# A change to a kernel

A Trainium2 kernel in raw Bass. Each change is traced through the code before it is run; then its result is given, and at the end why.

## The inputs

From the reference program:

~~~python
D_MODEL = 1024
BATCH = 1
SEQ = 512
DEPTH = 1
DEC_BATCH = 8
DEC_SEQ = 8
PAST_LEN = 2048
PAGE_SIZE = 128
MIX_W = D_MODEL
ATT_W = MIX_W // 2
SGU_W = MIX_W - ATT_W
N_ATT_HEADS = 8
D_V = ATT_W // N_ATT_HEADS
D_QK = D_V // 2
N_SGU_GROUPS = 8
SGU_GC = SGU_W // N_SGU_GROUPS
CHUNK = 128
IN_W = 3 * ATT_W + 2 * SGU_W
N_EXPERT_GROUPS = 4
EXPERTS_PER_GROUP = 4
N_EXPERTS = N_EXPERT_GROUPS * EXPERTS_PER_GROUP
TOP_K_IN_GROUP = 2
D_EXPERT = D_MODEL // 2
Q_BLOCK = 128
KV_PAGES_PER_STEP = 8
EPS = 1e-6
kernel_name = "hymba_diffattn_sgu_hmoe_step"
F32 = jnp.float32
_drawn_inputs = setup_inputs
def setup_inputs(seed: int = 0) -> dict:
    key = jax.random.key(seed)
    ks = iter(jax.random.split(key, 48))
    def nrm(shape, scale):
        return jax.random.normal(next(ks), shape, F32) * scale
    n_pages = PAST_LEN // PAGE_SIZE
    n_pool = (5 * DEC_BATCH * n_pages) // 4
    page_table = jax.random.permutation(next(ks), n_pool)[:DEC_BATCH * n_pages].reshape(DEC_BATCH, n_pages).astype(jnp.int32)
    L = DEPTH
    return {
        "x_prompt": nrm((BATCH, SEQ, D_MODEL), 1.0),
        "x_sample": nrm((DEC_BATCH, DEC_SEQ, D_MODEL), 1.0),
        "cache_k": nrm((L, n_pool, PAGE_SIZE, N_ATT_HEADS, 2 * D_QK), 1.0),
        "cache_v": nrm((L, n_pool, PAGE_SIZE, N_ATT_HEADS, D_V), 1.0),
        "page_table": page_table,
        "c_prompt": nrm((BATCH, D_MODEL), 1.0),
        "c_sample": nrm((DEC_BATCH, D_MODEL), 1.0),
        "w_ada": nrm((L, D_MODEL, 6 * D_MODEL), 0.5 * D_MODEL ** -0.5),
        "b_ada": nrm((L, 6 * D_MODEL), 0.02),
        "g_pre_mix": 1.0 + nrm((L, D_MODEL), 0.05),
        "g_post_mix": 1.0 + nrm((L, D_MODEL), 0.05),
        "g_pre_ffn": 1.0 + nrm((L, D_MODEL), 0.05),
        "g_post_ffn": 1.0 + nrm((L, D_MODEL), 0.05),
        "w_in": nrm((L, D_MODEL, IN_W), D_MODEL ** -0.5),
        "lam_q1": nrm((L, D_QK), 0.1),
        "lam_k1": nrm((L, D_QK), 0.1),
        "lam_q2": nrm((L, D_QK), 0.1),
        "lam_k2": nrm((L, D_QK), 0.1),
        "g_subln": 1.0 + nrm((L, D_V), 0.05),
        "sgu_ln_g": 1.0 + nrm((L, SGU_W), 0.05),
        "sgu_ln_b": nrm((L, SGU_W), 0.02),
        "sgu_ws": nrm((L, N_SGU_GROUPS, CHUNK, CHUNK), CHUNK ** -0.5),
        "sgu_bs": 1.0 + nrm((L, N_SGU_GROUPS, CHUNK), 0.02),
        "w_out": nrm((L, MIX_W, D_MODEL), MIX_W ** -0.5),
        "w_rg": nrm((L, D_MODEL, N_EXPERT_GROUPS), D_MODEL ** -0.5),
        "b_rg": nrm((L, N_EXPERT_GROUPS), 0.01),
        "w_re": nrm((L, D_MODEL, N_EXPERTS), D_MODEL ** -0.5),
        "b_re": nrm((L, N_EXPERTS), 0.01),
        "w_gate": nrm((L, N_EXPERTS, D_MODEL, D_EXPERT), D_MODEL ** -0.5),
        "w_up": nrm((L, N_EXPERTS, D_MODEL, D_EXPERT), D_MODEL ** -0.5),
        "w_down": nrm((L, N_EXPERTS, D_EXPERT, D_MODEL), D_EXPERT ** -0.5),
    }
def setup_inputs(seed=0):
    import zlib
    import numpy as np
    out = dict(_drawn_inputs(seed))
    spreads = {}
    factors = {'g_post_ffn': 4.085,
     'lam_q1': 3.72,
     'lam_k1': 4.334,
     'lam_q2': 3.919,
     'lam_k2': 3.804,
     'sgu_bs': 4.377,
     'b_re': 7.126}
    for name, (base, spread) in spreads.items():
        noise = np.random.default_rng([zlib.crc32(name.encode()), seed]).standard_normal(out[name].shape)
        drawn = base * np.exp(spread * noise) if base else spread * noise
        out[name] = __import__('jax').numpy.asarray(drawn.astype(out[name].dtype))
    for name, factor in factors.items():
        out[name] = (out[name] * factor).astype(out[name].dtype)
    return out
~~~

## The kernel

This version passes the check below. Parts that the changes do not touch are left out, as marked.

~~~python
import math
from contextlib import ExitStack
import numpy as np
import concourse.bass as bass
from concourse import mybir
ALU = mybir.AluOpType
ACT = mybir.ActivationFunctionType
F32 = mybir.dt.float32
I32 = mybir.dt.int32
AX = mybir.AxisListType.X
P = 128
D = 1024
KC = D // P
SEQ = 512
SB, ST, NS = 8, 8, 64
TOK = SEQ + NS
NT = 5
# ... lines 18 to 20 left out
H, DV, DQK = 8, 64, 32
HP = H // 2
NE, DE = 16, 512
FC = DE // P
EPS = 1e-6
LAM_INIT = 0.8 - 0.6 * math.exp(0.0)
BIG = 1e37
UNIT = 4096
# ... lines 29 to 31 left out
HALF = P // 2
# ... lines 33 to 44 left out
def rows(t):
    return P if t < 4 else NS
# ... lines 47 to 79 left out
    at, parts = {}, []
# ... lines 81 to 83 left out
        at[name] = (n, a.shape[1])
# ... lines 85 to 91 left out
class Layout:
    RING, X, HT, MP = 0, 6 * UNIT, 6 * UNIT + 5120, 6 * UNIT + 9728
    QKT, V, MIX, CST = MP + 4096, MP + 8704, MP + 11264, MP + 16384
# ... lines 95 to 97 left out
        self.ring = [sb[:, s * UNIT:(s + 1) * UNIT] for s in range(6)] + \
            [self.at(self.QKT + 512 + UNIT * i, UNIT) for i in range(2)]
        self.hT = self.at(self.HT, KC * TOK).rearrange("p (k t) -> p k t", k=KC)
        self.qT = self.at(self.QKT, HP * TOK).rearrange("p (h t) -> p h t", h=HP)
        self.kT = self.at(self.QKT + HP * TOK, HP * TOK).rearrange("p (h t) -> p h t", h=HP)
        self.v = self.at(self.V, NT * 512).rearrange("p (t n) -> p t n", t=NT)
        self.mix = self.at(self.MIX, NT * D).rearrange("p (t n) -> p t n", t=NT)
        self.n_small = 0
    def at(self, off, n, p0=0, p1=P):
        return self.sb[p0:p1, off:off + n]
    def cst(self, name, p1=P):
        off, n = self.where[name]
        return self.at(self.CST + off, n, 0, p1)
# ... lines 111 to 114 left out
def chain(eng, sem, start=0):
    count = [start]
    def link(ins):
        count[0] += 1
        ins.then_inc(sem, 1)
# ... lines 120 to 137 stand in the diff
    return sum(u[3] == STATIC[n][3] for u in STATIC[:n + 1])
STATIC_USES = [sum(u[3] == s for u in STATIC) for s in range(8)]
def expert_slot(e, kind):
# ... lines 141 to 146 stand in the diff
        self.nc, self.a, self.o, self.ctx, self.ncst = nc, a, o, ctx, ncst
        sb = ctx.enter_context(nc.sbuf_tensor("sb", [P, Layout.CST + ncst + 528], F32))
        self.PS = ctx.enter_context(nc.psum_tensor("ps", [P, 8, 512], F32))
        self.L = Layout(sb, self.PS, where, ncst)
        L = self.L
        self.ints = ctx.enter_context(nc.sbuf_tensor("ints", [P, 112], I32))
        self.ck, self.cv = (a[n].rearrange("l n (j r) h d -> (l n j) (r h d)", r=ROWKEYS)
                            for n in ("cache_k", "cache_v"))
        self.ring_full = [self.lasting(f"ring_full{s}") for s in range(8)]
# ... lines 156 to 159 left out
        self.ada_done, self.mod_sb, self.mod_out, self.pages_in = (
            self.lasting(n) for n in ("ada_done", "mod_sb", "mod_out", "pages_in"))
        self.staged = self.lasting("staged")
        self.mod_outs = self.lasting("mod_outs")
# ... lines 164 to 173 left out
        self.lam = L.at(L.take(136), 136)
        self.w_r = L.at(L.take(160), 160).rearrange("p (k n) -> p k n", k=KC)
        self.gsub = L.at(L.take(DV), DV)
# ... lines 177 to 180 left out
        self.weights = self.lam[:, 100:110].rearrange("p (t j) -> p t j", t=NT)
        self.x1 = L.at(L.X, NT * D).rearrange("p (t n) -> p t n", t=NT)
    def sem(self, name):
        self.passing.append(self.nc.alloc_semaphore(name=name))
        return self.passing[-1]
# ... lines 186 to 193 left out
    def condition(self, block):
        nc, a, L, PS = self.nc, self.a, self.L, self.PS
# ... lines 196 to 217 left out
        c0 = L.X + 2048 + 256
        scale, shift = (L.at(c0 + 72 * i, 72).rearrange("p (k c) -> p k c", k=KC) for i in range(2))
# ... lines 220 to 222 left out
        half = self.stats[:, 44:45]
# ... lines 224 to 260 left out
        def _(act):
# ... lines 262 to 282 left out
            for j in range(4):
                src = a["b_ada"].rearrange("a (r j n) -> a j r n", r=3, j=4)[:, j]
# ... lines 285 to 361 left out
        PS, L = self.PS, self.L
# ... lines 363 to 365 left out
        PS, L = self.PS, self.L
# ... lines 367 to 373 left out
        PS, L = self.PS, self.L
# ... lines 375 to 381 left out
        PS, L = self.PS, self.L
# ... lines 383 to 387 left out
    def load_unit(self, sp, unit):
        kind, r, j, slot = unit
        if kind == "ada":
            src = self.a["w_ada"][0].rearrange("(k p) n -> p k n", p=P)[:, 2 * j:2 * j + 2, 2048 * r:2048 * (r + 1)]
            dst = self.L.ring[slot].rearrange("p (k n) -> p k n", k=2)
        else:
            col = 512 * WIN_COL[WIN_ORDER[j]]
            src = self.a["w_in"][0, :, col:col + 512].rearrange("(k p) n -> p k n", p=P)
            dst = self.L.ring[slot].rearrange("p (k n) -> p k n", k=KC)
        sp.dma_start(dst, src).then_inc(self.ring_full[slot], 16)
    def ada_round(self, pe, r):
        bank, n = 7, ADA_SEQS if r else 32
# ... lines 400 to 419 left out
    def mod_store_samples(self, eng, r):
        eng.wait_ge(self.mod_sb, 4 * r + 1)
        for j in range(4):
            col = slice(512 * (4 * r + j), 512 * (4 * r + j + 1))
            eng.dma_start(self.mod[0:NS, col].rearrange("(b t) n -> b t n", t=ST),
                          self.modst[32 * j + 1:32 * j + 9, r, :].unsqueeze(1).to_broadcast([SB, ST, 512])
                          ).then_inc(self.mod_outs, 16)
    def project(self, block):
# ... lines 428 to 452 stand in the diff
        @block.sync
        def _(sp):
            for u in STATIC[6:]:
                before = [x for x in STATIC[:STATIC.index(u)] if x[3] == u[3]][-1]
                if before[0] == "win":
                    sp.wait_ge(grp_done, NT * (before[2] + 1))
                else:
                    sp.wait_ge(self.ada_done, before[1] + 1)
                self.load_unit(sp, u)
# ... lines 462 to 469 stand in the diff
            pool.dma_start(lng, a["sgu_ln_g"].partition_broadcast(P)).then_inc(ln_in, 16)
            pool.dma_start(lnb, a["sgu_ln_b"].partition_broadcast(P)).then_inc(ln_in, 16)
            for i, n in enumerate(("lam_q1", "lam_k1", "lam_q2", "lam_k2")):
                pool.dma_start(self.lam[:, 32 * i:32 * i + 32], a[n].partition_broadcast(P)).then_inc(lam_in, 16)
            pool.dma_start(self.gsub, a["g_subln"].partition_broadcast(P)).then_inc(lam_in, 16)
# ... lines 475 to 479 left out
            for t in range(NT):
# ... lines 481 to 483 left out
                pool.tensor_tensor(self.stats[0:n, 11:12], self.stats[0:n, 10:11], L.cst("half", n)[:, 0:1],
                                   ALU.pow).then_inc(rs_done, 1)
            pool.wait_ge(vs_ready, 4)
            pool.dma_start(o["sgu_prompt"][0, 0], E[(s0 + 3) % 4]).then_inc(vs_out, 16)
            pool.wait_ge(vs_ready, 5)
            pool.dma_start(o["sgu_sample"][0].rearrange("b t n -> (b t) n"), E[(s0 + 4) % 4][0:NS]).then_inc(vs_out, 16)
        @block.scalar
# ... lines 491 to 506 stand in the diff
                    if cb == "u":
                        act.wait_ge(u_done, tb + 1)
                    if cb == "k":
# ... lines 510 to 528 stand in the diff
        def _(dve):
            link = chain(dve, dchain)
            def post(m):
                c, t = groups[m]
                r, i = rows(t), posts_to(m) - 1
                dve.wait_ge(post_done, i + 1)
                if c == "s" and t == 4:
                    dve.wait_ge(self.w8_made, 2)
                bank = PS[:, 4 + i % 2, :]
                if c == "s":
                    bias = self.bsT if t < 4 else self.bs8
                    dve.tensor_tensor(L.mix[0:r, t, 512:].rearrange("p (g n) -> p g n", g=H),
# ... lines 541 to 548 stand in the diff
                e = E[n % 4][0:r]
                if t == 4:
                    dve.wait_ge(grp_done, n + 1)
                    link(dve.tensor_copy(half, PS[NS:P, n % 4, :]))
                    dve.tensor_tensor(PS[0:NS, n % 4, :], PS[0:NS, n % 4, :], half, ALU.add).then_inc(summed, 1)
                if c == "s":
# ... lines 555 to 559 left out
                    dve.bn_aggr(mv[0:r], self.stats[0:r, 0:6]).then_inc(bn_done, 1)
                    dve.wait_ge(rs_done, t + 1)
                    link(dve.tensor_scalar(e, e, mv[0:r, 0:1], self.stats[0:r, 11:12], ALU.subtract, ALU.mult))
                    link(dve.tensor_tensor(e, e, lng[0:r], ALU.mult))
                    dve.tensor_tensor(e, e, lnb[0:r], ALU.add).then_inc(vs_ready, 1)
                elif c == "u":
                    if t == 0:
                        post(n - 1)
# ... lines 568 to 574 stand in the diff
                                                  L.cst("pagerow").to_broadcast([P, 16]), ALU.mult, ALU.add))
                    link(dve.tensor_copy(self.ints[:, 64:80], self.row_f))
                    for h in range(H):
                        last = dve.tensor_scalar_mul(self.dist_bias[:, h, :], L.cst("dist"), -2.0 ** -(h + 1))
                    link(last)
                    dve.wait_ge(lam_in, 80)
                    for j in range(2):
                        last = dve.tensor_tensor_reduce(out=L.mix[:, j, 0:32], in0=lam[:, 64 * j:64 * j + 32],
                                                        in1=lam[:, 64 * j + 32:64 * j + 64], scale=1.0, scalar=0.0,
# ... lines 584 to 593 stand in the diff
                    self.mod_evac(dve, ADA_AFTER.index((c, t)) + 1)
                if n == s0 + 1:
                    self.spatial_weights_dve(dve)
                if n == s0 + 2:
# ... lines 598 to 604 stand in the diff
                c, t = groups[m]
                r, i = rows(t), posts_to(m) - 1
                if i >= 2:
                    pe.wait_ge(post_ev, i - 1)
                bank = PS[:, 4 + i % 2, :]
                if c == "s":
                    pe.wait_ge(vs_ready, t + 1)
# ... lines 612 to 625 left out
            for n, (c, t) in enumerate(groups):
                r = rows(t)
                slot = WIN[n // NT]
# ... lines 629 to 650 left out
                    self.spatial_rows_pe(pe)
                if n >= 3 and groups[n - 3][0] == "s":
                    post(n - 3)
                if n - 1 in posts and groups[n - 1][0] != "s":
# ... lines 655 to 661 stand in the diff
        pool.wait_ge(self.staged, k + 1)
        self.stand_apart(pool)
        pool.indirect_dma_start(self.L.ring[slot], None, cache,
                                bass.IndirectOffsetOnAxis(ap=index, axis=0)).then_inc(self.pages_full[slot], 16)
    def head_norm(self, dve, link, o, sq, ss, dst, r, need, give, k):
        heads = o.rearrange("p (h d) -> p h d", h=H)
        link(dve.tensor_tensor(sq, o, o, ALU.mult))
        dve.tensor_reduce(ss[0:r], sq.rearrange("p (h d) -> p h d", h=H), AX, ALU.add).then_inc(need, 1)
        dve.wait_ge(give, k)
        link(dve.tensor_tensor(heads, heads, ss[0:r].unsqueeze(2).to_broadcast([r, H, DV]), ALU.mult))
        return dve.tensor_tensor(dst.rearrange("p (h d) -> p h d", h=H), heads,
                                 self.gsub[0:r].unsqueeze(1).to_broadcast([r, H, DV]), ALU.mult)
    def power(self, pool, link, ss, n, r, scale, done):
# ... lines 675 to 705 stand in the diff
                cols = slice(512 * c, 512 * c + 512)
# ... lines 707 to 738 stand in the diff
                    act.wait_ge(t_done, m + 1)
                    if m >= 2:
                        act.wait_ge(pv_done, m - 1)
# ... lines 742 to 752 stand in the diff
                dve.wait_ge(exp_done, 2 * m + 2)
                link(dve.reciprocal(cf[:, q:q + 1], sums[:, q + 1:q + 2]))
# ... lines 755 to 769 stand in the diff
                    w, q = P * (i + 1), 2 * n
                    if n >= 3:
                        dve.wait_ge(t_done, n - 2)
# ... lines 773 to 803 stand in the diff
                    if m >= 2:
                        pe.wait_ge(at_done, m - 1)
                    for b in range(work[m][0] + 1):
# ... lines 807 to 821 stand in the diff
    def attend_sample(self, block):
        nc, a, L, PS = self.nc, self.a, self.L, self.PS
        names = ("k_tr", "kt_act", "kt_dve", "scores", "s_read", "q_st", "max", "exp", "coef", "pt", "at_act",
                 "at_dve", "pv", "o_hi", "o_lo", "o_ready", "past_in")
# ... lines 826 to 830 left out
        dchain, own_st, rs_done, o_own = (self.sem("d_" + n) for n in ("setup", "own_st", "reciprocal", "o_own"))
        n0 = L.X
        past = L.at(n0, PAST)
        S = [L.at(n0 + 2048 + 2112 * i, 2112) for i in range(2)]
        kt = [L.at(n0 + 6272 + 2048 * i, 2048).rearrange("p (h n) -> p h n", h=HP) for i in range(2)]
        at = L.at(n0 + 10368, 17 * NS).rearrange("p (g n) -> p g n", g=17)
        osb = L.at(n0 + 11456, 256, 0, NS)
# ... lines 838 to 844 left out
        mx, nm, sums, rs = self.stats[:, 0:5], self.stats[:, 8:10], self.stats[:, 10:12], self.stats[:, 12:14]
# ... lines 846 to 855 left out
        def _(sp):
            sp.wait_ge(k_tr, 16 * SB)
            for c in range(2):
                sp.dma_start(L.ring[W_OUT[c]].rearrange("p (k n) -> p k n", k=KC),
                             a["w_out"][0, :, 512 * c:512 * c + 512].rearrange("(p k) n -> p k n", k=KC)
                             ).then_inc(self.ring_full[W_OUT[c]], 16)
# ... lines 862 to 893 left out
        def _(act):
# ... lines 895 to 903 left out
            def step(b, par, keys, vals):
# ... lines 905 to 922 left out
                if keys:
                    act.wait_ge(m_ready, b + 1)
                    act.activation(S[par], S[par], ACT.Exp, bias=nm[:, par:par + 1],
                                   accum_out=sums[:, par:par + 1]).then_inc(exp_done, 1)
            looped(act, step)
        @block.vector
        def _(dve):
# ... lines 930 to 947 left out
            def bias_max(b, ch, par):
# ... lines 949 to 951 left out
                dve.tensor_tensor_reduce(out=S[par][:, 512 * ch:512 * ch + n],
                                         in0=PS[:, 4 + (par + ch) % 2, 0:n],
                                         in1=past[:, 512 * ch:512 * ch + n] if ch < 4 else own,
                                         scale=1.0, scalar=-3e38, op0=ALU.add, op1=ALU.max,
                                         accum_out=mx[:, ch:ch + 1]).then_inc(s_read, 1)
# ... lines 957 to 1011 left out
        def _(pe):
            def transposes(b, ch, par):
                slot = K_SLOT[par][ch // 2]
# ... lines 1015 to 1025 left out
            def scores(b, ch, par):
                bank = PS[:, 4 + (par + ch) % 2, :]
# ... lines 1028 to 1037 left out
            def weights(f, part, par):
# ... lines 1039 to 1054 left out
            def values(f):
# ... lines 1056 to 1060 left out
                for half in range(2):
                    slot = V_SLOT[half] if differs(f, SB - 1) else LAST_V_SLOT[half]
# ... lines 1063 to 1101 left out
        slot = expert_slot(e, kind)[0]
# ... lines 1103 to 1106 left out
        nc, a, L, PS = self.nc, self.a, self.L, self.PS
# ... lines 1108 to 1123 left out
        sq = L.at(L.QKT + 4096, 512, 0, NS)
        hv = [L.at(L.V + D * i, D) for i in range(2)]
        osb = L.at(L.V + 2048, 512, 0, NS)
# ... lines 1127 to 1156 left out
        self.slotf, self.chosen, self.part = slotf, take("chosen", 10), take("part", 10)
# ... lines 1158 to 1165 left out
        halves, summed = self.sem("e_halves"), self.sem("e_summed")
        half = L.at(L.V + 2048, 512, 0, NS)
# ... lines 1168 to 1179 left out
        def _(sp):
            sp.wait_ge(self.sample["pv"], SB)
            sp.wait_ge(mod_in, 16 * 5)
            for i in range(NT):
                sp.wait_ge(x_in[i], 16)
            for kind in range(3):
                self.load_expert(sp, 0, 0, kind)
            self.load_expert(sp, 1, 1, 0)
            sp.wait_ge(proj_done, 4)
            self.load_expert(sp, 1, 1, 1)
            self.load_expert(sp, 1, 1, 2)
        @block.gpsimd
        def _(pool):
            link = chain(pool, pchain)
            for i, t in enumerate(ORDER):
                n = rows(t)
                for s, ready, done in ((ss1, sq1, rs1), (ss2, sq2, rs2)):
                    pool.wait_ge(ready, i + 1)
                    self.power(pool, link, s[:, t:t + 1], 1, n, 1.0 / D, done)
                if i == 1:
                    pool.wait_ge(ss_ready, 1)
                    self.power(pool, link, ss8, H, NS, 1.0 / DV, ss_power)
# ... lines 1202 to 1518 left out
        L = self.L
# ... lines 1520 to 1533 left out
        act.activation(y, y, ACT.Copy, scale=self.weights[0:n, t, 0:1]).then_inc(self.scaled, 1)
# ... lines 1535 to 1540 left out
    def experts(self, block):
        nc, L, PS = self.nc, self.L, self.PS
        x_tr, xt_d = self.x_tr, self.xt_d
        (xt_a, g_done, u_done, sg_done, h_done, h_tr, ht_ev, d_done, y_a, y_d, ix_done) = (
            self.sem("f_" + n) for n in ("xt_a", "gate", "up", "silu", "h", "h_tr", "ht_ev", "down",
                                         "y_a", "y_d", "index"))
        xg_in = [self.sem("f_xg_in0"), self.sem("f_xg_in1")]
        y_out = [self.sem("f_y_out0"), self.sem("f_y_out1")]
        B = self.expert_buffers()
# ... lines 1550 to 1644 left out
                    act.activation(tile_of("hT", par, FC, n), bank(4, n), ACT.Copy).then_inc(ht_ev, 1)
# ... lines 1646 to 1715 left out
                        dve.tensor_scalar(self.diag[j], L.cst("ident", NS)[:, 0:NS], self.weights[0:NS, 4, j:j + 1], None,
                                          ALU.mult).then_inc(self.diag_made, 1)
# ... lines 1718 to 1779 left out
                hT = tile_of("hT", par, FC, n)
# ... lines 1781 to 1815 left out
    def later_tiles(self, block):
        nc, L, PS = self.nc, self.L, self.PS
# ... lines 1818 to 1820 left out
        B = self.expert_buffers()
        k3 = lambda x, k: x.rearrange("p (k t) -> p k t", k=k)
        xg, xT, sg, h, hT, y = (B[n][0] for n in ("xg", "xT", "sg", "h", "hT", "y"))
        y = B["xT"][1]
        w_in = [self.sem("g_w_in" + str(i)) for i in range(3)]
        slots = [L.ring[EXPERT[i]] for i in (4, 5, 6)]
# ... lines 1827 to 1844 left out
        def _(sp):
            def tile(j):
                e = sp.value_load(self.ints[0:1, bass.ds(48 + j, 1)], min_val=0, max_val=NE - 1)
                for kind, n in enumerate(("w_gate", "w_up", "w_down")):
                    sp.dma_start(slots[kind], self.a[n][0][bass.ds(e, 1)].rearrange(
                        "a (p k) n -> p (a k n)", k=FC if kind == 2 else KC)).then_inc(w_in[kind], 16)
                sp.wait_ge(y_ready, 2 * j + 2)
                sp.dma_start(self.y_more[bass.ds(j * P, P)], y).then_inc(y_out, 16)
            looped(sp, tile, ahead=lambda: sp.wait_ge(blank, 16))
# ... lines 1854 to 1877 left out
        def _(act):
            def tile(j):
                act.wait_ge(x_tr, j + 1)
                act.activation(xT[:, 0:512], PS[:, 2, :], ACT.Copy).then_inc(xt, 1)
                act.wait_ge(gate, j + 1)
                act.activation(sg, PS[:, 0, :], ACT.Silu).then_inc(silu, 1)
                act.wait_ge(h_tr, j + 1)
                act.activation(hT, PS[:, 4, :], ACT.Copy).then_inc(ht, 1)
                act.wait_ge(down, j + 1)
                act.activation(y[:, 0:512], PS[:, 5, :], ACT.Copy).then_inc(y_ready, 1)
            looped(act, tile, lambda: act.wait_ge(self.added, NT))
# ... lines 1889 to 1943 left out
        a, o, L, PS = self.a, self.o, self.L, self.PS
        sq, rs, out_done, stored, y_done, y_sum = (
            self.sem("h_" + n) for n in ("sq", "rs", "out", "stored", "y", "y_sum"))
# ... lines 1947 to 1976 left out
        def _(pool):
            link = chain(pool, self.sem("pool_chain_h"))
            for t in range(NT):
                pool.wait_ge(sq, t + 1)
                self.power(pool, link, self.rstd[:, t:t + 1], 1, rows(t), 1.0 / D, rs)
        @block.scalar
        def _(act):
            for t in range(NT):
                n = rows(t)
                if t == 1:
                    self.scale(act, EARLY)
                if t % 2:
                    act.wait_ge(y_sum, t // 2 + 1)
                else:
                    act.wait_ge(y_done, t + 1)
                act.activation(L.at(L.HT + D * t, D, 0, n), yb[t][1][0:n] if t % 2 else sums(t, n), ACT.Square,
                               accum_out=self.rstd[0:n, t:t + 1]).then_inc(sq, 1)
# ... lines 1994 to 2000 left out
            def finish(t):
                n = rows(t)
                y = yb[t][1 if t < 4 else 0][0:n]
                dve.wait_ge(rs, t + 1)
                if t % 2:
                    dve.wait_ge(y_sum, t // 2 + 1)
                link(dve.scalar_tensor_tensor(y, y if t % 2 else sums(t, n), self.rstd[0:n, t:t + 1], ga[t // 4][0:n],
                                              ALU.mult, ALU.mult))
                dve.tensor_tensor(y, y, self.x1[0:n, t, :], ALU.add).then_inc(out_done, 1)
# ... lines 2010 to 2018 left out
        def _(sp):
            for t in range(NT):
                sp.wait_ge(out_done, t + 1)
                sp.dma_start(y_o[t], yb[t][1 if t < 4 else 0][0:rows(t)]).then_inc(stored, 16)
            sp.wait_ge(stored, 16 * NT)
# ... lines 2024 to 2031 left out
    where, table, _ = constant_table()
# ... lines 2033 to 2049 left out
    _, table, past = constant_table()
# ... lines 2051 to 2058 left out
~~~

## The check

Each version is built for the chip and then run in the instruction-level simulator with its race detector on. The run must end, and the outputs must be finite and agree with the reference within bounds. A version can fail by a data race, a semaphore race, a deadlock, NaN or inf, wrong values, a read of memory that it has not written, or a refusal by the build. The simulator fills memory that was never written with NaN and refuses most reads of bytes that still belong to an earlier tile.

## Change 1, to the kernel above

~~~diff
--- before.py
+++ after.py
@@ -120,18 +120,21 @@
         eng.wait_ge(sem, count[0])
     link.count, link.sem = count, sem
     return link
-ADA = [[0, 1, 2, 3], [3, 4, 5, 0], [3, 4, 5, 0]]
-WIN = [4, 5, 0, 1, 2]
+ADA = [[0, 1, 2, 3], [1, 2, 3, 4], [1, 2, 3, 4]]
+WIN = [4, 5, 0, 5, 2]
 WIN_ORDER = ["k", "s", "u", "v", "q"]
 WIN_COL = {"q": 0, "k": 1, "v": 2, "u": 3, "s": 4}
-ADA_AFTER = [("v", 2), ("q", 2)]
+ADA_AFTER = [("s", 2), ("u", 1)]
+BESIDE = WIN_ORDER[3:]
 K_SLOT = [[0, 1], [2, 3]]
 V_SLOT = [4, 5]
 LAST_V_SLOT = K_SLOT[0]
 W_OUT = [2, 3]
 EXPERT = [4, 5, 0, 1, 2, 3, 6, 7]
-STATIC = [("ada", 0, j, s) for j, s in enumerate(ADA[0])] + [("win", 0, c, s) for c, s in enumerate(WIN)] + \
-         [("ada", r, j, s) for r in (1, 2) for j, s in enumerate(ADA[r])]
+STATIC = [("ada", 0, j, s) for j, s in enumerate(ADA[0])] + [("win", 0, c, s) for c, s in enumerate(WIN[:3])] + \
+         [("ada", r, j, s) for r in (1, 2) for j, s in enumerate(ADA[r])] + \
+         [("win", 0, 3 + c, s) for c, s in enumerate(WIN[3:])]
+ATTEND_SLOT = 3
 ADA_SEQS = 9
 def fills(kind, r, j):
     n = STATIC.index(next(u for u in STATIC if u[:3] == (kind, r, j)))
@@ -141,6 +144,14 @@
     q = 3 * e + kind
     slot = EXPERT[q % 8]
     return slot, STATIC_USES[slot] + (slot in W_OUT) + q // 8 + 1
+def group_at(c, t):
+    return 3 * NT + len(BESIDE) * t + (c == "v")
+def beside(n):
+    t, k = n // H + 1, n % H
+    if n >= 4 * H:
+        return []
+    return [[("q", t, 0), ("q", t, 1)], [("q", t, 2)], [("q", t, 3)], [("turn", t, 0)],
+            [("v", t, 0)], [("v", t, 1)], [("v", t, 2)], [("v", t, 3)]][k]
 class Program:
     def __init__(self, nc, a, o, where, ncst, ctx):
         self.passing = []
@@ -428,25 +439,25 @@
         nc, a, o, L, PS = self.nc, self.a, self.o, self.L, self.PS
         grp_done, evac_done, post_done, post_ev = (self.sem(n) for n in ("grp_done", "evac_done", "post_done",
                                                                          "post_evac"))
-        bn_done, rs_done, vs_ready, u_done, k_out, v_out, vs_out, ln_in = (
-            self.sem(n) for n in ("bn_done", "rs_done", "vs_ready", "u_done", "k_out", "v_out", "vs_out", "ln_in"))
+        bn_done, rs_done, vs_ready, u_done, k_out, vs_out, ln_in = (
+            self.sem(n) for n in ("bn_done", "rs_done", "vs_ready", "u_done", "k_out", "vs_out", "ln_in"))
         dchain, pchain = self.sem("dve_chain_b"), self.sem("pool_chain_b")
-        lam_in, lam_sum, lam_exp = (self.sem(n) for n in ("lam_in", "lam_sum", "lam_exp"))
-        self.grp_done, self.evac_done, self.post_ev, self.posts = grp_done, evac_done, post_ev, 3 * NT
-        summed = self.sem("summed")
-        half = L.mix[0:NS, 3, 0:512]
+        lam_in, lam_sum = self.sem("lam_in"), self.sem("lam_sum")
+        self.lam_sum = lam_sum
+        self.grp_done, self.evac_done, self.post_done, self.post_ev = grp_done, evac_done, post_done, post_ev
+        self.u_done = u_done
+        summed = self.summed = self.sem("summed")
+        half = self.half = L.mix[0:NS, 3, 0:512]
         lam = self.lam
         self.dist_bias = L.at(L.MP, 4096).rearrange("p (h n) -> p h n", h=H)
         k_outs = [k_out] + [self.sem(f"k_out{i}") for i in range(1, 4)]
-        E = [L.at(L.X + 512 * i, 512) for i in range(4)]
+        E = self.E = [L.at(L.X + 512 * i, 512) for i in range(4)]
         lng, lnb = L.at(L.V + 1536, 512), L.at(L.V + 2048, 512)
-        groups = [(c, t) for c in WIN_ORDER for t in range(NT)]
-        posts = [n for n, (c, t) in enumerate(groups) if c in "skq"]
+        groups = [(c, t) for c in WIN_ORDER[:3] for t in range(NT)]
+        posts = [n for n, (c, t) in enumerate(groups) if c in "sk"]
         mv = self.stats[:, 8:10]
         k_o = [o["k_prompt"][0, 0, t * P:(t + 1) * P].rearrange("t h d -> t (h d)") for t in range(4)] + \
             [o["k_sample"][0].rearrange("b t h d -> (b t) (h d)")]
-        v_o = [o["v_prompt"][0, 0, t * P:(t + 1) * P].rearrange("t h d -> t (h d)") for t in range(4)] + \
-            [o["v_sample"][0].rearrange("b t h d -> (b t) (h d)")]
         s0 = NT * WIN_ORDER.index("s")
         def posts_to(n):
             return sum(m <= n for m in posts)
@@ -462,8 +473,6 @@
             for r in (1, 2):
                 self.mod_store_prompt(sp, r)
                 self.mod_store_samples(sp, r)
-            sp.wait_ge(self.mod_out, 16 * 2)
-            sp.wait_ge(self.mod_outs, 16 * 8)
         @block.gpsimd
         def _(pool):
             link = chain(pool, pchain)
@@ -491,16 +500,13 @@
         def _(act):
             for n, (c, t) in enumerate(groups):
                 r = rows(t)
-                if c == "q" and t == 0:
-                    act.wait_ge(lam_sum, 1)
-                    act.activation(self.lam[:, 130:132], self.lam[:, 128:130], ACT.Exp).then_inc(lam_exp, 1)
                 act.wait_ge(grp_done, n + 1)
                 if t == 4:
                     act.wait_ge(summed, n // NT + 1)
                 src = PS[0:r, n % 4, :]
                 if n >= 4:
                     cb, tb = groups[n - 4]
-                    if cb in "skq":
+                    if cb in "sk":
                         act.wait_ge(post_done, posts_to(n - 4))
                     if cb == "s" and tb >= 3:
                         act.wait_ge(vs_out, 32)
@@ -510,19 +516,10 @@
                         act.wait_ge(k_outs[n % 4], 16 * sum(groups[m][0] == "k" for m in range(n % 4, n, 4)))
                 if c in "su":
                     act.activation(E[n % 4][0:r], src, ACT.Gelu_apprx_tanh).then_inc(evac_done, 1)
-                elif c == "v":
-                    if t == 0:
-                        act.wait_ge(post_done, posts_to(s0 + 4))
-                    act.activation(L.v[0:r, t, :], src, ACT.Copy).then_inc(evac_done, 1)
+                else:
+                    act.activation(E[n % 4][0:r], src, ACT.Copy).then_inc(evac_done, 1)
                     act.wait_ge(evac_done, n + 1)
-                    act.dma_start(v_o[t], L.v[0:r, t, :]).then_inc(v_out, 16)
-                else:
-                    act.activation(E[n % 4][0:r], src, ACT.Copy,
-                                   scale=DQK ** -0.5 if c == "q" else 1.0).then_inc(evac_done, 1)
-                    if c == "k":
-                        act.wait_ge(evac_done, n + 1)
-                        act.dma_start(k_o[t], E[n % 4][0:r]).then_inc(k_outs[n % 4], 16)
-            act.wait_ge(v_out, 16 * NT)
+                    act.dma_start(k_o[t], E[n % 4][0:r]).then_inc(k_outs[n % 4], 16)
             for i in range(4):
                 act.wait_ge(k_outs[i], 16 * sum(c == "k" and m % 4 == i for m, (c, _) in enumerate(groups)))
         @block.vector
@@ -541,8 +538,7 @@
                                       bank[0:r].rearrange("p (g n) -> p g n", g=H),
                                       bias[0:r].unsqueeze(2).to_broadcast([r, H, 64]), ALU.add).then_inc(post_ev, 1)
                 else:
-                    dst = L.kT if c == "k" else L.qT
-                    dve.tensor_copy(dst[:, :, t * P:t * P + r],
+                    dve.tensor_copy(L.kT[:, :, t * P:t * P + r],
                                     bank.rearrange("p (h t) -> p h t", h=HP)[:, :, 0:r]).then_inc(post_ev, 1)
             for n, (c, t) in enumerate(groups):
                 r = rows(t)
@@ -568,7 +564,7 @@
                         dve.wait_ge(post_ev, posts_to(n - 1))
                     dve.wait_ge(evac_done, n + 1)
                     dve.tensor_tensor(L.mix[0:r, t, 512:], e, L.mix[0:r, t, 512:], ALU.mult).then_inc(u_done, 1)
-                elif c == "v" and t == 0:
+                if (c, t) == ("u", 2):
                     dve.wait_ge(self.pages_in, 16 * NPAGE // 2)
                     link(dve.tensor_copy(self.row_f, self.ints[:, 64:80]))
                     link(dve.scalar_tensor_tensor(self.row_f, self.row_f, float(PAGEROWS),
@@ -584,10 +580,6 @@
                                                         op0=ALU.mult, op1=ALU.add, accum_out=lam[:, 128 + j:129 + j])
                     last.then_inc(lam_sum, 1)
                     link(dve.tensor_scalar_mul(self.gsub, self.gsub, 1.0 - LAM_INIT))
-                elif c == "q" and t == 1:
-                    dve.wait_ge(lam_exp, 1)
-                    link(dve.tensor_tensor(lam[:, 132:133], lam[:, 130:131], lam[:, 131:132], ALU.subtract))
-                    link(dve.tensor_scalar(lam[:, 133:134], lam[:, 132:133], -1.0, -LAM_INIT, ALU.mult, ALU.add))
                 if (c, t) in ADA_AFTER:
                     if ADA_AFTER.index((c, t)) == 0:
                         dve.wait_ge(self.g_in, 16 * 8)
@@ -598,7 +590,6 @@
                     self.spatial_rows_dve(dve)
                 if n - 1 in posts and not (c == "u" and t == 0):
                     post(n - 1)
-            post(len(groups) - 1)
         @block.tensor
         def _(pe):
             def post(m):
@@ -655,7 +646,6 @@
                     post(n - 1)
                 if (c, t) in ADA_AFTER:
                     self.ada_round(pe, ADA_AFTER.index((c, t)) + 1)
-            post(len(groups) - 1)
     def load_pages(self, pool, cache, b, half, slot, k):
         index = self.ints[:, 80 + slot:81 + slot]
         pool.tensor_copy(index, self.ints[:, bass.ds(64 + 2 * b + half, 1)]).then_inc(self.staged, 1)
@@ -675,31 +665,44 @@
         link(pool.tensor_scalar(ss[0:r], ss[0:r], scale, EPS, ALU.mult, ALU.add))
         pool.tensor_tensor(ss[0:r], ss[0:r], self.L.cst("half", r)[:, 0:n], ALU.pow).then_inc(done, 1)
     def attend_prompt(self, block):
-        nc, a, L, PS = self.nc, self.a, self.L, self.PS
-        (s_done, s_read, m_ready, exp_done, a_ready, t_done, at_done, pv_done, o_read, ss_ready, ss_power) = (
-            self.sem("c_" + n) for n in ("scores", "scores_read", "max", "exp", "weights", "transposed", "evacuated",
+        nc, a, o, L, PS = self.nc, self.a, self.o, self.L, self.PS
+        (s_done, s_read, exp_done, a_ready, t_done, at_done, pv_done, o_read, ss_ready, ss_power) = (
+            self.sem("c_" + n) for n in ("scores", "scores_read", "exp", "weights", "transposed", "evacuated",
                                          "pv", "o_read", "ss_ready", "ss_power"))
         dchain, pchain, zeroed = self.sem("dve_chain_c"), self.sem("pool_chain_c"), self.sem("c_zeroed")
-        n0 = L.X
-        pb = [[L.at(n0 + 4096 + 1024 * i + 512 * j, 512) for j in range(2)] for i in range(3)]
-        at = [L.at(n0 + 7168 + 512 * i, 512).rearrange("p (b q) -> p b q", b=4) for i in range(2)]
-        osb, sq = L.at(n0 + 8192, 512), L.at(n0 + 8704, 512)
+        squared, v_out, lam_exp = self.sem("c_squared"), self.sem("v_out"), self.sem("lam_exp")
+        grp_done, evac_done, post_done, post_ev = self.grp_done, self.evac_done, self.post_done, self.post_ev
+        n0 = L.X + 2048
+        osb, sq = L.at(n0, 512), L.at(n0 + 512, 512)
+        nm, sums, cf, r1 = (L.at(n0 + 1024 + 64 * i, 64) for i in range(4))
+        slot = L.ring[ATTEND_SLOT]
+        pb = [[slot[:, 1024 * i + 512 * j:1024 * i + 512 * j + 512] for j in range(2)] for i in range(3)]
+        at = [slot[:, 3072 + 512 * i:3584 + 512 * i].rearrange("p (b q) -> p b q", b=4) for i in range(2)]
         ss = self.stats[:, 16:24]
-        mx, nm, sums, cf, r1 = (L.at(n0 + 9216 + 64 * i, 64) for i in range(5))
-        qz = [L.at(n0 + 2048 * i, 2048).rearrange("p (h g q) -> p h g q", h=HP, g=4) for i in range(2)]
-        q_zero = self.sem("c_q_zero")
         lam = self.lam
         work = [(i, h) for i in range(4) for h in range(H)]
         N = len(work)
+        E = self.E
+        v_o = [o["v_prompt"][0, 0, t * P:(t + 1) * P].rearrange("t h d -> t (h d)") for t in range(4)] + \
+            [o["v_sample"][0].rearrange("b t h d -> (b t) (h d)")]
+        def bank_of(c, t):
+            return 6 if (c, t) == ("v", 0) else 7
+        @block.sync
+        def _(sp):
+            for t in range(NT):
+                sp.wait_ge(evac_done, group_at("v", t) + 1)
+                sp.dma_start(v_o[t], L.v[0:rows(t), t, :]).then_inc(v_out, 16)
+            sp.wait_ge(v_out, 16 * NT)
+            sp.wait_ge(self.mod_out, 16 * 2)
+            sp.wait_ge(self.mod_outs, 16 * 8)
         @block.gpsimd
         def _(pool):
             link = chain(pool, pchain)
+            pool.wait_ge(grp_done, 3 * NT)
+            self.load_pages(pool, self.ck, 0, 0, K_SLOT[0][0], 0)
             pool.wait_ge(self.ada_done, 3)
-            pool.wait_ge(self.grp_done, 5 * NT)
-            for k, (cache, b, slots) in enumerate(((self.ck, 0, K_SLOT[0]), (self.ck, 1, K_SLOT[1]),
-                                                   (self.cv, 0, V_SLOT))):
-                for half in range(2):
-                    self.load_pages(pool, cache, b, half, slots[half], 2 * k + half)
+            self.load_pages(pool, self.ck, 0, 1, K_SLOT[0][1], 1)
+            self.load_pages(pool, self.cv, 0, 0, V_SLOT[0], 2)
             link(pool.memset(L.mix[:, 4, 0:512], 0.0))
             unused = self.y_rows[FIXED * P:(LAST[0] + 1) * P].rearrange("(i q p) n -> p i q n", i=WIDE - 1, p=HALF)
             for c in range(2):
@@ -707,32 +710,48 @@
                 pool.dma_start(unused[:, :, 3, cols], L.mix[0:HALF, 4:5, 0:512].to_broadcast([HALF, WIDE - 1, 512])
                                ).then_inc(zeroed, 16)
                 pool.dma_start(unused[:, WIDE - 2, 2, cols], L.mix[0:HALF, 4, 0:512]).then_inc(zeroed, 16)
-            for i in range(4):
+            for i in range(3):
                 pool.wait_ge(ss_ready, i + 1)
                 self.power(pool, link, ss, H, P, 1.0 / DV, ss_power)
+            pool.wait_ge(grp_done, group_at("q", 4) + 1)
+            self.load_pages(pool, self.ck, 1, 0, K_SLOT[1][0], 3)
+            pool.wait_ge(grp_done, group_at("v", 4) + 1)
+            self.load_pages(pool, self.cv, 0, 1, V_SLOT[1], 4)
+            pool.wait_ge(pv_done, N)
+            self.load_pages(pool, self.ck, 1, 1, K_SLOT[1][1], 5)
+            pool.wait_ge(ss_ready, 4)
+            self.power(pool, link, ss, H, P, 1.0 / DV, ss_power)
             pool.wait_ge(zeroed, 64)
         @block.scalar
         def _(act):
-            def place_q(i):
-                if i >= 2:
-                    act.wait_ge(s_done, 2 * H * (i - 1))
-                for g in range(4):
-                    act.activation(qz[i % 2][:, :, g, :], L.qT[:, :, P * i:P * i + P], ACT.Copy,
-                                   scale=L.cst("group")[:, g:g + 1]).then_inc(q_zero, 1)
-            act.wait_ge(self.post_ev, self.posts)
-            act.wait_ge(self.mod_out, 16 * 2)
-            act.wait_ge(self.mod_outs, 16 * 8)
-            place_q(0)
+            def project(c, t):
+                r, src = rows(t), PS[0:rows(t), bank_of(c, t), :]
+                act.wait_ge(grp_done, group_at(c, t) + 1)
+                if t == 4:
+                    act.wait_ge(self.summed, 4 + (c == "v"))
+                if c == "q":
+                    if t == 0:
+                        act.wait_ge(self.u_done, NT)
+                    elif t >= 2:
+                        act.wait_ge(post_done, 2 * NT + t - 1)
+                    act.activation(E[t % 2][0:r], src, ACT.Copy, scale=DQK ** -0.5).then_inc(evac_done, 1)
+                else:
+                    if t == 0:
+                        act.wait_ge(post_done, 2 * NT)
+                    act.activation(L.v[0:r, t, :], src, ACT.Copy).then_inc(evac_done, 1)
+            act.wait_ge(self.lam_sum, 1)
+            act.activation(lam[:, 130:132], lam[:, 128:130], ACT.Exp).then_inc(lam_exp, 1)
+            act.wait_ge(self.ada_done, 3)
+            project("q", 0)
+            project("v", 0)
             for n in range(N + 2):
                 if n < N:
-                    act.wait_ge(m_ready, n + 1)
                     w = P * (work[n][0] + 1)
                     for j in range(2):
                         q = 2 * n + j
+                        act.wait_ge(s_read, q + 1)
                         act.activation(pb[n % 3][j][:, 0:w], pb[n % 3][j][:, 0:w], ACT.Exp, bias=nm[:, q:q + 1],
-                                       accum_out=sums[:, q:q + 1]).then_inc(exp_done, 1)
-                if n % H == 3 and n // H < 3:
-                    place_q(n // H + 1)
+                                       scale=-1.0, accum_out=sums[:, q:q + 1]).then_inc(exp_done, 1)
                 if n >= 2:
                     m = n - 2
                     i, h = work[m]
@@ -742,11 +761,21 @@
                     act.activation(at[m % 2][:, 0:i + 1, :],
                                    PS[:, 4 + m % 2, 0:P * (i + 1)].rearrange("p (b q) -> p b q", q=P),
                                    ACT.Copy).then_inc(at_done, 1)
+                for c, t, part in beside(n):
+                    if c != "turn" and part == 3:
+                        project(c, t)
         @block.vector
         def _(dve):
             link = chain(dve, dchain)
-            dve.wait_ge(self.mod_out, 16 * 2)
-            dve.wait_ge(self.mod_outs, 16 * 8)
+            def turned(t):
+                r = rows(t)
+                dve.wait_ge(post_done, 2 * NT + t + 1)
+                dve.tensor_copy(L.qT[:, :, t * P:t * P + r],
+                                PS[:, 7, :].rearrange("p (h t) -> p h t", h=HP)[:, :, 0:r]).then_inc(post_ev, 1)
+            def summed(c):
+                dve.wait_ge(grp_done, group_at(c, 4) + 1)
+                link(dve.tensor_copy(self.half, PS[NS:P, 7, :]))
+                dve.tensor_tensor(PS[0:NS, 7, :], PS[0:NS, 7, :], self.half, ALU.add).then_inc(self.summed, 1)
             def weights(m):
                 w, q = P * (work[m][0] + 1), 2 * m
                 p1, p2 = pb[m % 3][0][:, 0:w], pb[m % 3][1][:, 0:w]
@@ -755,15 +784,29 @@
                 link(dve.scalar_tensor_tensor(cf[:, q:q + 1], sums[:, q:q + 1], lam[:, 133:134], cf[:, q:q + 1],
                                               ALU.mult, ALU.mult))
                 dve.scalar_tensor_tensor(p1, p2, cf[:, q:q + 1], p1, ALU.mult, ALU.add).then_inc(a_ready, 1)
-            def finish(i):
+            heads = osb.rearrange("p (h d) -> p h d", h=H)
+            def taken(i):
                 dve.wait_ge(pv_done, H * (i + 1))
                 l1 = sums[:, 16 * i:16 * i + 16].rearrange("p (h j) -> p h j", j=2)[:, :, 0]
                 link(dve.reciprocal(r1[:, 0:H], l1))
-                dve.tensor_tensor(osb.rearrange("p (h d) -> p h d", h=H),
-                                  PS[:, 6 + i % 2, :].rearrange("p (h d) -> p h d", h=H),
+                dve.tensor_tensor(heads, PS[:, 6, :].rearrange("p (h d) -> p h d", h=H),
                                   r1[:, 0:H].unsqueeze(2).to_broadcast([P, H, DV]), ALU.mult).then_inc(o_read, 1)
+            def squares(i):
                 dve.wait_ge(o_read, i + 1)
-                self.head_norm(dve, link, osb, sq, ss, L.mix[:, i, 0:512], P, ss_ready, ss_power, i + 1)
+                dve.tensor_tensor(sq, osb, osb, ALU.mult).then_inc(squared, 1)
+                dve.wait_ge(squared, i + 1)
+                dve.tensor_reduce(ss, sq.rearrange("p (h d) -> p h d", h=H), AX, ALU.add).then_inc(ss_ready, 1)
+            def normed(i):
+                dve.wait_ge(ss_power, i + 1)
+                link(dve.tensor_tensor(heads, heads, ss.unsqueeze(2).to_broadcast([P, H, DV]), ALU.mult))
+                link(dve.tensor_tensor(L.mix[:, i, 0:512].rearrange("p (h d) -> p h d", h=H), heads,
+                                       self.gsub.unsqueeze(1).to_broadcast([P, H, DV]), ALU.mult))
+            dve.wait_ge(self.mod_sb, 9)
+            dve.wait_ge(self.ada_done, 3)
+            dve.wait_ge(lam_exp, 1)
+            link(dve.tensor_tensor(lam[:, 132:133], lam[:, 130:131], lam[:, 131:132], ALU.subtract))
+            link(dve.tensor_scalar(lam[:, 133:134], lam[:, 132:133], -1.0, -LAM_INIT, ALU.mult, ALU.add))
+            turned(0)
             for n in range(N + 1):
                 if n < N:
                     i, h = work[n]
@@ -773,31 +816,75 @@
                     for j in range(2):
                         dve.wait_ge(s_done, 2 * n + j + 1)
                         dve.tensor_tensor_reduce(out=pb[n % 3][j][:, 0:w], in0=PS[:, 2 * (n % 2) + j, 0:w],
-                                                 in1=self.dist_bias[:, h, 384 - P * i:512], scale=1.0, scalar=-3e38,
-                                                 op0=ALU.add, op1=ALU.max,
-                                                 accum_out=mx[:, q + j:q + j + 1]).then_inc(s_read, 1)
-                    dve.wait_ge(s_read, 2 * n + 2)
-                    dve.tensor_scalar_mul(nm[:, q:q + 2], mx[:, q:q + 2], -1.0).then_inc(m_ready, 1)
+                                                 in1=self.dist_bias[:, h, 384 - P * i:512], scale=-1.0, scalar=3e38,
+                                                 op0=ALU.add, op1=ALU.min,
+                                                 accum_out=nm[:, q + j:q + j + 1]).then_inc(s_read, 1)
                 if n >= 1:
                     weights(n - 1)
-                if n % H == 4 and n // H >= 1:
-                    finish(n // H - 1)
-            finish(3)
+                for c, t, part in beside(n):
+                    if c == "turn":
+                        turned(t)
+                    elif t == 4 and part == 3:
+                        summed(c)
+                if n < N and n >= H:
+                    if n % H == 2:
+                        taken(n // H - 1)
+                    if n % H == 3:
+                        squares(n // H - 1)
+                    if n % H == 4:
+                        normed(n // H - 1)
+            taken(3)
+            squares(3)
+            normed(3)
         @block.tensor
         def _(pe):
-            pe.wait_ge(self.evac_done, 5 * NT)
-            pe.wait_ge(self.post_ev, self.posts)
+            def product(c, t, part):
+                number = WIN_ORDER.index(c)
+                w = L.ring[WIN[number]].rearrange("p (k n) -> p k n", k=KC)
+                bank = bank_of(c, t)
+                if part == 0:
+                    if t == 0:
+                        pe.wait_ge(self.ring_full[WIN[number]], 16 * fills("win", 0, number))
+                    else:
+                        pe.wait_ge(post_ev, 2 * NT + t + (c == "v"))
+                    if c == "q" and t >= 2:
+                        pe.wait_ge(evac_done, group_at("v", t - 1) + 1)
+                if t < 4:
+                    for k in (2 * part, 2 * part + 1):
+                        last = pe.matmul(PS[:, bank, :], L.hT[:, k, t * P:t * P + P], w[:, k, :],
+                                         start=k == 0, stop=k == KC - 1)
+                else:
+                    for c0, k in ((0, part), (NS, part + KC // 2)):
+                        last = pe.matmul(PS[c0:c0 + NS, bank, :], L.hT[:, k, SEQ:TOK], w[:, k, :],
+                                         start=part == 0, stop=part == KC // 2 - 1)
+                if part == 3:
+                    last.then_inc(grp_done, 1)
+            def turn(t):
+                r = rows(t)
+                pe.wait_ge(evac_done, group_at("q", t) + 1)
+                for h in range(HP):
+                    last = pe.transpose(PS[:, 7, P * h:P * h + r], E[t % 2][0:r, P * h:P * h + P],
+                                        L.cst("ident", r)[:, 0:r])
+                last.then_inc(post_done, 1)
             pe.wait_ge(self.mod_sb, 9)
+            for part in range(4):
+                product("q", 0, part)
+            for part in range(4):
+                product("v", 0, part)
+            turn(0)
             for n in range(N + 3):
                 if n < N:
                     i, h = work[n]
+                    if n == 0:
+                        pe.wait_ge(evac_done, 3 * NT)
                     if n >= 2:
                         pe.wait_ge(s_read, 2 * (n - 1))
                     if h == 0:
-                        pe.wait_ge(q_zero, 4 * (i + 1))
+                        pe.wait_ge(post_ev, 2 * NT + i + 1)
                     for j in range(2):
-                        pe.matmul(PS[:, 2 * (n % 2) + j, 0:P * (i + 1)], qz[i % 2][:, h // 2, 2 * (h % 2) + j, :],
-                                  L.kT[:, h // 2, 0:P * (i + 1)], start=True, stop=True).then_inc(s_done, 1)
+                        r = 32 * (2 * (h % 2) + j)
+                        pe.matmul(PS[:, 2 * (n % 2) + j, 0:P * (i + 1)], L.qT[r:r + 32, h // 2, P * i:P * i + P],
+                                  L.kT[r:r + 32, h // 2, 0:P * (i + 1)], start=True, stop=True).then_inc(s_done, 1)
                 if 2 <= n < N + 2:
                     m = n - 2
                     pe.wait_ge(a_ready, m + 1)
@@ -807,15 +894,22 @@
                         last = pe.transpose(PS[:, 4 + m % 2, P * b:P * b + P], pb[m % 3][0][:, P * b:P * b + P],
                                             L.cst("ident"))
                     last.then_inc(t_done, 1)
+                for c, t, part in beside(n):
+                    if c == "turn":
+                        turn(t)
+                    else:
+                        product(c, t, part)
                 if n >= 3:
                     m = n - 3
                     i, h = work[m]
                     pe.wait_ge(at_done, m + 1)
-                    if h == 0 and i >= 2:
-                        pe.wait_ge(o_read, i - 1)
+                    if h == 0:
+                        pe.wait_ge(evac_done, group_at("v", i) + 1)
+                        if i:
+                            pe.wait_ge(o_read, i)
                     for c in COLS:
                         for b in range(i + 1):
-                            last = pe.matmul(PS[c:c + 64, 6 + i % 2, DV * h:DV * h + DV],
+                            last = pe.matmul(PS[c:c + 64, 6, DV * h:DV * h + DV],
                                              at[m % 2][:, b, c:c + 64],
                                              L.v[:, b, DV * h:DV * h + DV], start=b == 0, stop=b == i)
                     last.then_inc(pv_done, 1)
~~~

### Trace

1. Hunks in order.
 - Tables: `ADA` rounds 1 and 2 move to slots 1 to 4. `WIN` puts v in slot 5 and q in slot 2. `ADA_AFTER` moves to (s,2) and (u,1). `STATIC` is reordered, and `ATTEND_SLOT = 3`.
 - Helper `group_at` numbers the ten v and q groups, and `beside` places eight of them, those with t from 1 to 4.
 - `project`: 15 groups k, s, u remain. v and q, their posts and waits leave. The page-index arithmetic on `ints[:, 64:80]` and the two lam reductions move to (u,2).
 - `attend_prompt`: scratch moves to slot 3 and X+2048. v and q products run in banks 6 and 7. Page loads are split up, scores use 32-row operands, and scores are negated.

2. Ring loads. After the first six units come u→slot 0 (`ada_done` ≥ 1), ada1→1,2,3 (`ada_done` ≥ 1), ada1→4 (before is win k, `grp_done` ≥ 5), ada2→1..4 (`ada_done` ≥ 2), v→5 (before is win s, `grp_done` ≥ 10), q→2 (`ada_done` ≥ 3). PE does round 1 after n=7 and round 2 after n=11, so each wait is met without PE needing a later load. `fills("win",0,4)` on slot 2 counts ada0, ada1, ada2 and q, giving 4, so the wait is 64. Slot 5 for v gives 2.

3. Semaphore numbering. `group_at("q",t)` = 15+2t and `group_at("v",t)` = 16+2t. PE issues q0 (grp 16), v0 (17), then q1 at n=2 (18), v1 at n=7 (19), up to q4 at n=26 (24) and v4 at n=31 (25). ACT's `evac_done` has the same order. `post_done` and `post_ev` reach 10 in `project` (five k, five s), and turn(t) makes 11+t. The last project group is u, so the dropped `post(len(groups) - 1)` had nothing left to post.

4. Bank 7. q0 waits for `mod_sb` 9. turn(0) waits for evac 16. q1 waits `post_ev` 11, and v1 waits 12 (turn(1) read). q2 waits `evac_done` 19, which is v1. Bank 6: v0 is evacuated at 17. PV of m=0 waits `evac_done` ≥ 17, and m=8 waits `evac_done` ≥ 19 and `o_read` ≥ 1. Single-engine turns are closed by these waits.

5. Can the engines block? A middle trip, n=10 and 11: PE step 10 issues scores 10, transposes m=8 (`a_ready` 9, DVE step 9), q2 part 3, PV m=7. ACT step 10 does exp 10, evacuates at 8, then q2. DVE step 10 does `taken(0)` on `pv_done` 8, which is PE step 10. PE step 11 turn(2) waits ACT step 10, and PV m=8 waits `o_read` 1. DVE step 11 waits that turn. No cycle appears. At the end, n=31, v4's sum on DVE waits `grp_done` 25, and ACT follows with `summed` 5. Pool takes `ss_ready` 3 (DVE step 27), then grp 24, 25 and `pv_done` 32 before `ss_ready` 4. `taken(3)` needs only `pv_done` 32. No deadlock found.

6. Scratch. Slot 3: 3·1024 + 2·512 = 4096 = UNIT. Its last loaded unit is ada2, and DVE and ACT both wait `ada_done` 3. The page load into slot 3 waits `pv_done` 32. X+2048 to X+3328 holds osb, sq and four 64-wide arrays. Whether `modst` lies there is in left-out lines. E[0] for q0 waits `u_done` 5, and q2 waits `post_done` 11.

7. Negated scores. `scale=-1.0` with min from 3e38 gives nm = -max, if the scale applies to the sum. Exp with scale -1 and bias nm gives exp(s - max). ACT waits `s_read` q+1 per half, which covers both out and accum. Values agree on that reading.

8. Score operands: `L.qT[r:r + 32, ...]` and kT at r = 0, 32, 64, 96. The Trainium skill's TensorE page allows row tiles starting at those four. Its PSUM page forbids two row tiles writing one bank at once, but j=0 and j=1 use different banks, and a bank is reused only after `s_read` 2(n-1). Legal.

9. Page loads: who writes what Pool reads? `load_pages` begins with `pool.tensor_copy(index, self.ints[:, bass.ds(64 + 2 * b + half, 1)])`. The final values in those columns come from DVE's `link(dve.tensor_copy(self.ints[:, 64:80], self.row_f))`, now executed at (u,2), n=12, after `pages_in`. The first load is guarded only by `pool.wait_ge(grp_done, 3 * NT)`, i.e. PE finishing n=14. Does that imply DVE passed n=12?

10. Follow the ordering from DVE into PE. PE n=14 uses bank 2, last held by n=10, so reuse needs ACT's evacuation of n=10. That evacuation waits `post_done` for group 6, not a late DVE event. PE's last post, m=9 at n=12, waits `vs_ready` 5 (DVE n=9) and `post_ev` 8, which is DVE's post of group 7, made at its n=8. ada round 2 at n=11 precedes DVE's `mod_evac(2)`, so there DVE waits on PE. ACT's `u_done` 1 wait at n=14 comes after `grp_done` 15 and concerns DVE n=10. Nothing printed makes PE n=14 wait for DVE n=12.

11. Does Pool learn of it elsewhere? Its project work ends with `vs_ready` 5 (DVE n=9). The next wait, `ada_done` 3, is PE's at n=11. `stand_apart` comes after the index copy and its body is left out. ACT waits `lam_sum`, incremented by DVE after the conversion, but Pool does not. PE lines 629 to 650 are left out and show no known dependency.

12. Did the old order hold? Pool waited `grp_done` 25. PE's post of group 22 at n=23 needed `post_ev` 11, which is DVE's post of group 20, after its conversion at n=15. So the conversion was ordered before the read. The move to grp 15 loses that chain, and the loads of ck half 1 and cv half 0 have the same gap.

13. Weighing. The rest of the protocol traces through. The unordered pair is Pool's read of `ints[:, 64]` (and 65) against DVE's write of `ints[:, 64:80]`. Simulated timing may well put DVE first, so values could be right, but the race detector looks for order. The forecast is a data race on the page indices, with doubt only over the left-out PE lines.

Verdict before the run: it fails with a data race (chance of passing: 27 in 100).

### Result

The version failed with a data race.

~~~text
RaceCondition: Single-core race (core 0)
READ(ints) without proper synchronization with prior op WRITE(ints) that updates pages_in to 16, but this READ only waited on pages_in >= 0. The prior op is SDMA packets on SWDGE queue 0 (qPoolDynamic) engines 0,1,2,3,4,5,6,7,8,9,10,11,12,13,14,15 (#11 on engine 0).
Prior Instruction I-351 :  PL DMACopy out=[dt.int32@ints_set+64:[[112, 16], [1, 16], [1, 1]]] in=[dt.int32@in_page_table_set:[[0, 16], [8, 16], [1, 1]]] queue=qPoolDynamic mode=Copy oob_is_err=True cce_op=AluOpType.bypass single_packet=False ant_dge_precooked=False  update:S[pages_in]+=16
Current Instruction I-950 :  PL TensorCopy wait:S[grp_done]>=15 out=[dt.int32@ints_set+80:[[112, 128], [1, 1]]] in=[dt.int32@ints_set+64:[[112, 128], [1, 1]]]  update:S[staged]++1
~~~

## Trying a fix

Step 9 found it. I-950, Pool's `tensor_copy` of `ints[:, 64]`, waited only on `grp_done` >= 15; I-351 is the page-table DMA raising `pages_in`, which DVE awaits before its conversion at (u, 2). Pool needs `lam_sum` 1, raised after that conversion; one wait covers all six loads.

~~~diff
--- before.py
+++ after.py
@@ -700,4 +700,5 @@
             link = chain(pool, pchain)
             pool.wait_ge(grp_done, 3 * NT)
+            pool.wait_ge(self.lam_sum, 1)
             self.load_pages(pool, self.ck, 0, 0, K_SLOT[0][0], 0)
             pool.wait_ge(self.ada_done, 3)
~~~

The conversion is linked, so DVE sees it complete before the reduce that raises `lam_sum`; the wait then orders both the page-table DMA and the conversion before every index copy. Pool has already issued the `lam_in` DMAs DVE needs, so no cycle arises. The count reaches 1 once and stays. What remains is a second fault hidden by the first: `modst` may overlap the new scratch, or the negated reduction or the 32-row operands may misbehave. Chance of passing: 72 in 100.

The patched version passed the check.

The run confirms that `pool.wait_ge(self.lam_sum, 1)` closes the race and brings no deadlock in the simulator; the patched version was not run on a chip. The patch cures the fault and keeps the early, split page loads. It orders somewhat more than the fault needs: the first load now also waits for `dist_bias`, `lam_in` and the two reductions. A semaphore raised after the conversion itself would be a narrower place.

## Why change 1 failed

The deciding rule is the Trainium skill's DMA page: data has landed only once the full semaphore increment has arrived. Its overview adds that engines are independent. Before the change, the wait for `grp_done` 25 gave Pool that order, by the chain in step 12.

On a chip a lagging DVE would let Pool use raw page numbers as row indices and gather wrong keys, so harm is possible (not run).

The trace in hindsight. The forecast was right. Steps 9 to 11 decided it. The message names the page-table DMA as the writer, where step 13 named DVE's conversion; the same missing edge leaves both open, and one wait closes both. Step 12's chain through group 22 and `post_ev` 11 recounts correctly. Steps 6 and 11 rested on left-out lines (`modst`, `stand_apart`, PE's lines), and step 7 on a reading of the scale. The patched version keeps these parts, so the check raises no objection to the scratch at X+2048, the negated scores or the new semaphore counts.

To carry over. When a consumer is moved ahead of an old wide wait, list every producer that wait covered through other engines, DMA completions included, and find for each a chain of waits that still reaches the consumer.
